# A change to a kernel

A Trainium2 kernel in Tile. Each change is traced through the code before it is run; then its result is given, and at the end why.

## The inputs

From the reference program:

~~~python
D_MODEL = 1024
BATCH = 1
SEQ = 512
DEPTH = 1
CHUNK = 128
RET_HEADS = 4
RET_DK = 128
RET_DV = 256
RET_QK_W = RET_HEADS * RET_DK
RET_V_W = RET_HEADS * RET_DV
SGU_GROUPS = 4
SGU_W = 1024
SGU_GW = SGU_W // SGU_GROUPS
D_FF = 2816
CONV_W = 3
ROPE_BASE = 10000.0
EPS = 1e-6
IN_SPLITS = (RET_QK_W, RET_QK_W, RET_V_W, RET_V_W, SGU_W, SGU_W, D_MODEL, D_MODEL)
IN_W = sum(IN_SPLITS)
HEAD_DIM = 64
A_HEADS = 8
A_KV_HEADS = 2
IDX_HEADS = 8
IDX_DIM = 64
TOPK_MAX = 256
B_HEADS = 8
B_KV_HEADS = 2
WINDOW = 128
Q_BLOCK = 128
D_FF_2 = 4 * D_MODEL
ROPE_THETA = 10000.0
RMS_EPS = 1e-6
LN_EPS = 1e-6
A_Q = A_HEADS * HEAD_DIM
A_KV = A_KV_HEADS * HEAD_DIM
IDX_Q = IDX_HEADS * IDX_DIM
B_Q = B_HEADS * HEAD_DIM
B_KV = B_KV_HEADS * HEAD_DIM
SPLIT_SIZES = (A_Q, A_KV, A_KV, IDX_Q, IDX_DIM, IDX_HEADS, B_Q, B_KV, B_KV, D_MODEL, D_MODEL)
D_IN = sum(SPLIT_SIZES)
_drawn_inputs = setup_inputs
def setup_inputs(seed=0):
    out = dict(first_inputs(seed))
    for name, value in second_inputs(seed + 1).items():
        if name != "x":
            out[name + "_2"] = value
    return out
def setup_inputs(seed=0):
    import zlib
    import numpy as np
    out = dict(_drawn_inputs(seed))
    spreads = {}
    factors = {'sgu_ln_b': 3.733,
     'b_spatial': 4.121,
     'conv_b': 3.042,
     'attn_norm_w_2': 8.0,
     'idx_k_norm_w_2': 8.0,
     'idx_k_norm_b_2': 8.0,
     'sinks_2': 41.012,
     'mlp_norm_w_2': 4.093,
     'final_norm_w_2': 8.05}
    for name, (base, spread) in spreads.items():
        noise = np.random.default_rng([zlib.crc32(name.encode()), seed]).standard_normal(out[name].shape)
        drawn = base * np.exp(spread * noise) if base else spread * noise
        out[name] = __import__('jax').numpy.asarray(drawn.astype(out[name].dtype))
    for name, factor in factors.items():
        out[name] = (out[name] * factor).astype(out[name].dtype)
    return out
~~~

## The kernel

This version passes the check below.

~~~python
from contextlib import ExitStack
import concourse.bass as bass
import concourse.tile as tile
from concourse import mybir
from concourse._compat import with_exitstack
F32 = mybir.dt.float32
F32R = mybir.dt.float32r
AF = mybir.ActivationFunctionType
ALU = mybir.AluOpType
AX = mybir.AxisListType
PSUM = bass.MemoryType.PSUM
P = 128
T = 512
NT = 4
D = 1024
KD = 8
EPS = 1e-6
FF1 = 2816
NEG = -3.0e38
CUT = -3.2e38
GONE = -3.4e38
MASKED = -1.0e30
NB_RAW = 3
NB_SPLIT = 5
LEAD = 3
LAG_N, LAG_T, LAG_V = 0.5, 1, 1
SWA_EVERY = 0.75
TOP_EVERY = 0.4
ATT_EVERY = 0.7
COLS = [
    ("sgu_ln_g", 8), ("sgu_ln_b", 8),
    ("conv_w0", 44), ("conv_w1", 44), ("conv_w2", 44), ("conv_b", 44),
]
COL_OFF = {}
_o = 0
for _n, _w in COLS:
    COL_OFF[_n] = _o
    _o += _w
NCOLS = _o
ROWS = [
    ("g_pre_mix", 1024), ("g_post_mix", 1024), ("g_pre_ffn", 1024), ("g_post_ffn", 1024),
    ("attn_norm_w_2", 1024), ("mlp_norm_w_2", 1024), ("final_norm_w_2", 1024), ("b_spatial", 512),
    ("idx_k_norm_w_2", 64), ("idx_k_norm_b_2", 64), ("sinks_2", 8), ("ret_decay_logit", 8),
]
ROW_OFF = {}
_o = 0
for _n, _w in ROWS:
    ROW_OFF[_n] = (_o, _w)
    _o += _w
NROWS = _o
class Weave:
    def __init__(self):
        self.tasks = []
        self.cur = 1.0
        self.inside = False
    def spawn(self, gen, lag=0):
        t = {"gen": gen, "cd": lag, "done": False}
        self.tasks.append(t)
        return t
    def run(self, gen):
        t = self.spawn(gen)
        self._step(t)
        if not self.inside:
            t["cd"] += self.cur
        return t
    def _step(self, t):
        try:
            t["cd"] += next(t["gen"])
        except StopIteration:
            t["done"] = True
            self.tasks.remove(t)
    def tick(self, w=1.0):
        self.inside = True
        for t in list(self.tasks):
            if t["done"]:
                continue
            t["cd"] -= w
            while t["cd"] <= 1e-6 and not t["done"]:
                self._step(t)
        self.inside = False
    def finish(self, ts):
        if isinstance(ts, dict):
            ts = [ts]
        while any(not t["done"] for t in ts):
            self.tick(0.5)
@with_exitstack
def tile_kernel(
    ctx: ExitStack,
    tc: tile.TileContext,
    x_in, cols_in, rows_in, wsp_in, tabs1_in, tabs2_in,
    w_in, w_ret_o, w_sgu_o, w_out, w_up, w_down,
    w_in_2, w_branch_a_2, w_branch_b_2, w_out_2, w_up_2, w_down_2,
    out,
):
    nc = tc.nc
    ctx.enter_context(tc.manual_schedule())
    const = ctx.enter_context(tc.tile_pool(name="const", bufs=1))
    gpool = ctx.enter_context(tc.tile_pool(name="gpool", bufs=2))
    small = ctx.enter_context(tc.tile_pool(name="small", bufs=48))
    big = ctx.enter_context(tc.tile_pool(name="big", bufs=13))
    wraw = ctx.enter_context(tc.tile_pool(name="wraw", bufs=NB_RAW))
    wsplit = ctx.enter_context(tc.tile_pool(name="wsplit", bufs=NB_SPLIT))
    tp = ctx.enter_context(tc.tile_pool(name="tp", bufs=3))
    tp2 = ctx.enter_context(tc.tile_pool(name="tp2", bufs=9))
    pp = ctx.enter_context(tc.tile_pool(name="pp", bufs=8, space=PSUM))
    wv = Weave()
    def bigt(shape, name, dt=F32):
        return big.tile(shape, dt, tag="big", name=name)
    def tmp(shape, name, dt=F32):
        return tp.tile(shape, dt, tag="t4", name=name)
    def tmp2(shape, name, dt=F32):
        return tp2.tile(shape, dt, tag="t2", name=name)
    def ps(name="ps"):
        return pp.tile([P, 512], F32, tag="ps", name=name)
    def sm(w, name):
        return small.tile([P, 16], F32, tag="sm", name=name)[:, :w]
    def split(hi, lo, src, eng=None):
        nc.scalar.activation(hi, src, AF.Copy)
        (eng or nc.vector).tensor_tensor(lo, src, hi.bitcast(F32), ALU.subtract)
    plan = []
    def a_units(src, c0, nf):
        return [(src, 0, KD, c0 + f * P, P) for f in range(nf)]
    def b_units(src, c0, ncol=512):
        nk = 1024 // ncol
        return [(src, k0, min(nk, KD - k0), c0, ncol) for k0 in range(0, KD, nk)]
    def down_units(src, K):
        return [(src, k0, 2, c * 512, 512) for k0 in range(0, K, 2) for c in range(2)]
    plan += a_units(w_in, 3072, 8)
    plan += b_units(w_in, 4096) + b_units(w_in, 4608)
    plan += b_units(w_in, 0) + b_units(w_in, 512)
    plan += a_units(w_sgu_o, 0, 8)
    plan += b_units(w_in, 1024) + b_units(w_in, 1536)
    plan += a_units(w_in, 2048, 8)
    plan += a_units(w_in, 6144, 8)
    plan += a_units(w_in, 5120, 8)
    plan += a_units(w_ret_o, 0, 8)
    plan += down_units(w_out, KD)
    for f in range(22):
        plan += a_units(w_up, f * P, 1) + a_units(w_up, FF1 + f * P, 1)
    plan += down_units(w_down, 22)
    plan += b_units(w_in_2, 768, 256) + b_units(w_in_2, 1024, 328)
    plan += b_units(w_in_2, 1352) + b_units(w_in_2, 1864, 256)
    plan += b_units(w_in_2, 0) + b_units(w_in_2, 512, 256)
    plan += a_units(w_in_2, 3144, 8)
    plan += [(w_branch_b_2, 0, 4, c * 256, 256) for c in range(4)]
    plan += a_units(w_in_2, 2120, 8)
    plan += [(w_branch_a_2, 0, 4, c * 256, 256) for c in range(4)]
    plan += down_units(w_out_2, KD)
    plan += a_units(w_up_2, 0, 32)
    plan += down_units(w_down_2, 32)
    class Stream:
        def __init__(self):
            self.raw, self.ready = {}, {}
            self.n_dma = self.n_hi = self.n_split = self.n_taken = self.n_done = 0
            self.eng = nc.vector
        def pump(self, limit=NB_RAW):
            while self.n_dma < len(plan) and self.n_dma - self.n_split < limit:
                src, k0, nk, c0, ncol = plan[self.n_dma]
                t = wraw.tile([P, nk, ncol], F32, tag="wr", name="wr")
                nc.sync.dma_start(
                    out=t,
                    in_=src[k0 * P:(k0 + nk) * P, c0:c0 + ncol].rearrange("(k p) n -> p k n", p=P))
                self.raw[self.n_dma] = t
                self.n_dma += 1
        def flush(self):
            while self.n_split < self.n_hi:
                i = self.n_split
                hi, lo = self.ready[i]
                self.eng.tensor_tensor(lo, self.raw.pop(i), hi.bitcast(F32), ALU.subtract)
                self.n_split += 1
                self.pump()
        def advance(self, lead):
            self.flush()
            while (self.n_hi < self.n_dma and self.n_hi - self.n_done < NB_SPLIT
                   and self.n_hi < self.n_taken + lead):
                _, _, nk, _, ncol = plan[self.n_hi]
                hi = wsplit.tile([P, nk, ncol], F32R, tag="wh", name="wh")
                lo = wsplit.tile([P, nk, ncol], F32R, tag="wl", name="wl")
                nc.scalar.activation(hi, self.raw[self.n_hi], AF.Copy)
                self.ready[self.n_hi] = (hi, lo)
                self.n_hi += 1
        def take(self, unit):
            assert plan[self.n_taken] == unit, (self.n_taken, plan[self.n_taken][1:], unit[1:])
            i = self.n_taken
            self.n_taken += 1
            if i >= self.n_hi:
                self.advance(0)
            if i >= self.n_split:
                self.flush()
            return self.ready.pop(i)
        def done(self, n=1):
            self.n_done += n
    W = Stream()
    def tick(w=1.0):
        W.advance(LEAD)
        wv.tick(w)
    def mm(q, lhs, rhs, start, stop):
        nc.tensor.matmul(q, lhs[0], rhs[0], start=start, stop=False)
        nc.tensor.matmul(q, lhs[0], rhs[1], start=False, stop=False)
        nc.tensor.matmul(q, lhs[1], rhs[0], start=False, stop=stop)
    class Act:
        def __init__(self, name, K):
            n = (K + 3) // 4
            self.hi = [bigt([P, 4, T], name + "h", F32R) for _ in range(n)]
            self.lo = [bigt([P, 4, T], name + "l", F32R) for _ in range(n)]
        def at(self, k, a, b):
            return self.hi[k // 4][:, k % 4, a:b], self.lo[k // 4][:, k % 4, a:b]
    def wslice(u, k, a, b):
        return u[0][:, k, a:b], u[1][:, k, a:b]
    def dense_a(units, act, evac, first=0, K=KD, pend=None):
        fi = 0
        held = []
        w = K / KD
        if pend:
            wv.finish(pend[:2])
        for un in units:
            u = W.take(un)
            for f in range(un[4] // P):
                q = ps()
                if len(held) < first:
                    wv.cur = w / 2
                    for k in range(K):
                        mm(q[:, :256], wslice(u, k, f * P, (f + 1) * P), act.at(k, 0, 256),
                           k == 0, k == K - 1)
                    held.append((u, q))
                    tick(w / 2)
                    if len(held) == first:
                        wv.finish(pend)
                        for u_, q_ in held:
                            for k in range(K):
                                mm(q_[:, 256:], wslice(u_, k, 0, P), act.at(k, 256, T),
                                   k == 0, k == K - 1)
                            W.done()
                            evac(fi, q_)
                            fi += 1
                            tick(w / 2)
                    continue
                wv.cur = 0.5
                for k in range(K):
                    mm(q, wslice(u, k, f * P, (f + 1) * P), act.at(k, 0, T), k == 0, k == K - 1)
                    if k == 3 and K == 8:
                        tick(0.5)
                if f == un[4] // P - 1:
                    W.done()
                evac(fi, q)
                fi += 1
                tick(0.5)
    def dense_b(units, act, evac):
        dense_bs([(units, evac)], act, [(0, 1, 2, 3)])
    def dense_bs(chunks, act, groups, pend=None):
        us = {}
        for gi, g in enumerate(groups):
            for ci, (units, evac) in enumerate(chunks):
                qs = {}
                for i, un in enumerate(units):
                    ncol = un[4]
                    if gi == 0:
                        us[ci, i] = W.take(un)
                    wv.cur = un[2] * max(ncol, 256) / 2048
                    for t in g:
                        if i == 0:
                            qs[t] = ps()
                            if pend:
                                wv.finish(pend[t])
                        for k in range(un[2]):
                            mm(qs[t][:, :ncol], act.at(un[1] + k, t * P, (t + 1) * P),
                               wslice(us[ci, i], k, 0, ncol), un[1] + k == 0, un[1] + k == KD - 1)
                        if i == len(units) - 1:
                            evac(t, qs[t])
                        if t % 2 == 1 and t != g[-1]:
                            tick(wv.cur)
                    if gi == len(groups) - 1:
                        W.done()
                    tick(wv.cur)
    def down(src, K, act_pair, finish):
        units = down_units(src, K)
        q2 = [[ps(), ps()] for _ in range(NT)]
        n = K // 2
        tail = []
        for kp in range(n):
            a = act_pair(kp)
            for c in range(2):
                u = W.take(units[2 * kp + c])
                if kp >= n - 2:
                    tail.append((kp, c, a, u))
                    continue
                for t in range(NT):
                    for k in range(2):
                        mm(q2[t][c], a(k, t * P, (t + 1) * P), wslice(u, k, 0, 512),
                           kp == 0 and k == 0, False)
                W.done()
                wv.cur = 1.0
                tick()
        for t in range(NT):
            for c in range(2):
                for kp, c_, a, u in tail:
                    if c_ != c:
                        continue
                    for k in range(2):
                        mm(q2[t][c], a(k, t * P, (t + 1) * P), wslice(u, k, 0, 512),
                           False, kp == n - 1 and k == 1)
                if t == NT - 1:
                    W.done(2)
                tick(0.5)
                wv.cur = 0
                finish(t, c, q2[t])
    def rows(name):
        o, w = ROW_OFF[name]
        return bass.AP(tensor=rows_in.tensor, offset=rows_in.offset + o, ap=[[0, P], [1, w]])
    def gload(name, eng=None):
        t = gpool.tile([P, D], F32, tag="g", name="g")
        (eng or nc.gpsimd).dma_start(out=t, in_=rows(name))
        nc.vector.tensor_scalar(t, t, 32.0, None, op0=ALU.mult)
        return t
    def col(name, i, n=1):
        o = COL_OFF[name] + i
        return cols[:, o:o + n]
    run = wv.run
    nhalf = const.tile([P, 1], F32, name="nhalf")
    nc.vector.memset(nhalf, -0.5)
    junk = const.tile([P, D], mybir.dt.bfloat16, name="junk")
    nc.scalar.activation(junk[:, 0:1], nhalf, AF.Gelu_apprx_tanh)
    x0 = [bigt([P, 2, D], "x0") for _ in range(2)]
    def load_x(t):
        nc.sync.dma_start(out=x0[t // 2][:, t % 2, :], in_=x_in[t * P:(t + 1) * P, :])
    load_x(0)
    g_pre = gload("g_pre_mix", nc.scalar)
    cols = const.tile([P, NCOLS], F32, name="cols")
    nc.scalar.dma_start(out=cols, in_=cols_in)
    load_x(1)
    W.pump(1)
    load_x(2)
    load_x(3)
    W.pump()
    wsp = const.tile([P, 512], F32, tag="wsp", name="wsp")
    nc.sync.dma_start(out=wsp, in_=wsp_in)
    tabs1 = const.tile([P, NT, 192], F32, tag="tabs", name="tabs1")
    nc.sync.dma_start(out=tabs1, in_=tabs1_in.rearrange("(t p) c -> p t c", p=P))
    dec = const.tile([P, 8], F32, name="dec")
    nc.sync.dma_start(out=dec, in_=rows("ret_decay_logit"))
    idxn = const.tile([P, 2, 64], F32, name="idxn")
    nc.sync.dma_start(out=idxn[:, 0, :], in_=rows("idx_k_norm_w_2"))
    nc.sync.dma_start(out=idxn[:, 1, :], in_=rows("idx_k_norm_b_2"))
    sinkb = const.tile([P, 8], F32, name="sinkb")
    nc.sync.dma_start(out=sinkb, in_=rows("sinks_2"))
    ident = const.tile([P, P], F32, name="ident")
    nc.gpsimd.memset(ident, 0.0)
    nc.gpsimd.affine_select(ident, ident, [[-1, P]], ALU.not_equal, 1.0, 0, 1)
    warm = ps()
    for _ in range(14):
        nc.tensor.transpose(warm[:, :P], ident, ident)
    ones = tmp2([P, P], "ones")
    nc.vector.memset(ones, 1.0)
    rb = tmp([P, 2, 512], "rb")
    nc.gpsimd.dma_start(out=rb[:, 1, :], in_=rows("b_spatial"))
    def rpow(src, eps, name):
        r = sm(1, name)
        nc.gpsimd.tensor_scalar(r, src, eps, None, op0=ALU.add)
        nc.gpsimd.tensor_tensor(r, r, nhalf, ALU.pow)
        return r
    def rms(xt):
        ss = sm(1, "ss")
        nc.scalar.activation(junk, xt, AF.Square, accum_out=ss)
        return rpow(ss, D * EPS, "rstd")
    def norm_T(t, xt, g, dst, lag=0.5):
        r = rms(xt)
        yield lag
        xn = tmp([P, D], "xn")
        nc.vector.scalar_tensor_tensor(xn, xt, r, g, ALU.mult, ALU.mult)
        yield lag
        for half in range(2):
            q = ps()
            for i in range(4):
                k = half * 4 + i
                nc.tensor.transpose(q[:, i * P:(i + 1) * P], xn[:, k * P:(k + 1) * P], ident)
            sl = slice(t * P, (t + 1) * P)
            split(dst.hi[half][:, :, sl], dst.lo[half][:, :, sl], q.rearrange("p (a b) -> p a b", a=4))
    def transposes(q, src, n):
        for i in range(n):
            nc.tensor.transpose(q[:, i * P:(i + 1) * P], src[:, i * P:(i + 1) * P], ident)
    def rope(q, dst, H, hf, cos, sin, grouped=False):
        n = H * 2 * hf
        v = q[:, :n].rearrange("p (h s c) -> p h s c", h=H, s=2)
        ta, tb = tmp2([P, n], "rope"), tmp2([P, n], "rope")
        a, b = (i.rearrange("p (h s c) -> p h s c", h=H, s=2) for i in (ta, tb))
        nc.vector.tensor_tensor(a, v, cos[:, None, None, :].to_broadcast([P, H, 2, hf]), ALU.mult)
        for s in range(2):
            nc.vector.tensor_tensor(
                b[:, :, s, :], v[:, :, 1 - s, :],
                sin[:, s, :][:, None, :].to_broadcast([P, H, hf]), ALU.mult)
        if grouped:
            a, b = (i.rearrange("p (g j c) -> p g j c", g=2, j=4) for i in (ta, tb))
            dst = dst.rearrange("p (j g) s c -> p g j (s c)", g=2)
        nc.gpsimd.tensor_tensor(dst, a, b, ALU.add)
    def post_norm(t, q, g):
        ss = sm(2, "ss2")
        nc.scalar.activation(junk[:, :512], q[0], AF.Square, accum_out=ss[:, 0:1])
        yield 99
        nc.scalar.activation(junk[:, :512], q[1], AF.Square, accum_out=ss[:, 1:2])
        s1 = sm(1, "ss1")
        nc.gpsimd.tensor_tensor(s1, ss[:, 0:1], ss[:, 1:2], ALU.add)
        r = rpow(s1, D * EPS, "rstd2")
        y = tmp([P, D], "y")
        for c in range(2):
            sl = slice(c * 512, (c + 1) * 512)
            nc.vector.scalar_tensor_tensor(y[:, sl], q[c], r, g[:, sl], ALU.mult, ALU.mult)
            eng = (nc.gpsimd, nc.vector)[c]
            eng.tensor_tensor(xrow(t)[:, sl], xrow(t)[:, sl], y[:, sl], ALU.add)
        yield 0.5
    def post_chain(norms, t, c, q, g, g_next, dst):
        if c == 0:
            def chain():
                yield from post_norm(t, q, g)
                yield from norm_T(t, xrow(t), g_next, dst)
            norms.append(run(chain()))
        else:
            norms[t]["cd"] = 0
            wv._step(norms[t])
            norms[t]["cd"] += wv.cur
    hT = Act("hT", KD)
    norms = [run(norm_T(t, x0[t // 2][:, t % 2, :], g_pre, hT)) for t in range(2)]
    W.advance(1)
    wv.finish(norms)
    W.advance(2)
    norms += [run(norm_T(t, x0[t // 2][:, t % 2, :], g_pre, hT)) for t in range(2, NT)]
    uT = [bigt([P, 4, T], "uT") for _ in range(2)]
    dense_a(a_units(w_in, 3072, 8), hT,
            lambda f, q: nc.scalar.activation(uT[f // 4][:, f % 4, :], q, AF.Gelu_apprx_tanh),
            first=4, pend=norms)
    z = [bigt([P, 2, D], "z") for _ in range(2)]
    znorms = []
    def zrow(t):
        return z[t // 2][:, t % 2, :]
    def z_norm(t):
        st = sm(12, "bn")
        for i in range(2):
            nc.vector.bn_stats(st[:, i * 6:(i + 1) * 6], zrow(t)[:, i * 512:(i + 1) * 512])
        mv = sm(2, "mv")
        nc.vector.bn_aggr(mv, st.rearrange("p (a b) -> p a b", a=2))
        r = rpow(mv[:, 1:2], EPS, "rz")
        yield 0.5
        nc.vector.tensor_scalar(zrow(t), zrow(t), mv[:, 0:1], r, op0=ALU.subtract, op1=ALU.mult)
    state = {}
    def sgu():
        q = ps()
        nc.tensor.matmul(q, ones, wsp, start=True, stop=True)
        nc.scalar.activation(rb[:, 0, :], q, AF.Copy)
        sguT = Act("sgu", 8)
        state["sgu"] = sguT
        ad = tmp([P, 8, P], "ad")
        for ci in range(8):
            g = ci // 2
            nc.vector.scalar_tensor_tensor(
                ad[:, ci, :], rb[:, 0, g * P:(g + 1) * P], col("sgu_ln_b", ci),
                rb[:, 1, g * P:(g + 1) * P], ALU.mult, ALU.add)
        yield 9.5
        wv.finish(znorms)
        ys = []
        def sp(ci):
            split(sguT.hi[ci // 4][:, ci % 4, :], sguT.lo[ci // 4][:, ci % 4, :], ys[ci])
        for ci in range(8):
            g = ci // 2
            q = ps()
            for n in range(NT):
                nc.tensor.matmul(
                    q[:, n * P:(n + 1) * P], zrow(n)[:, ci * P:(ci + 1) * P], wsp[:, g * P:(g + 1) * P],
                    start=True, stop=True)
            y = tmp2([P, T], "sg")
            nc.vector.scalar_tensor_tensor(
                y.rearrange("p (a b) -> p a b", a=4), q.rearrange("p (a b) -> p a b", a=4),
                col("sgu_ln_g", ci), ad[:, ci, :][:, None, :].to_broadcast([P, 4, P]),
                ALU.mult, ALU.add)
            nc.gpsimd.tensor_tensor(y, uT[ci // 4][:, ci % 4, :], y, ALU.mult)
            ys.append(y)
            yield 0.5
            if ci:
                sp(ci - 1)
        sp(7)
    sgu_task = run(sgu())
    for c in range(2):
        def ev(t, q, c=c):
            nc.scalar.activation(zrow(t)[:, c * 512:(c + 1) * 512], q, AF.Gelu_apprx_tanh)
            if c == 1:
                znorms.append(run(z_norm(t)))
        dense_b(b_units(w_in, 4096 + c * 512), hT, ev)
    lg = const.tile([P, 8], F32, name="lg")
    dd = None
    def log_gamma():
        na = sm(8, "d1")
        nc.vector.tensor_scalar(na, dec, -1.0, None, op0=ALU.mult)
        nc.vector.tensor_tensor(na, na, dec, ALU.min)
        e = sm(8, "d2")
        nc.scalar.activation(e, na, AF.Exp)
        s = sm(8, "d3")
        nc.vector.tensor_scalar(s, e, 2.0, None, op0=ALU.add)
        nc.vector.reciprocal(s, s)
        nc.vector.tensor_tensor(s, s, e, ALU.mult)
        s2 = sm(8, "d4")
        nc.vector.tensor_tensor(s2, s, s, ALU.mult)
        p = sm(8, "d5")
        nc.vector.tensor_scalar(p, s2, 1.0 / 17, None, op0=ALU.mult)
        for n in (15, 13, 11, 9, 7, 5, 3):
            nc.vector.scalar_tensor_tensor(p, p, 1.0 / n, s2, ALU.add, ALU.mult)
        nc.vector.scalar_tensor_tensor(p, p, 1.0, s, ALU.add, ALU.mult)
        nc.vector.tensor_scalar(lg, dec, 0.0, None, op0=ALU.min)
        nc.vector.scalar_tensor_tensor(lg, p, -2.0, lg, ALU.mult, ALU.add)
    def decay(hd):
        dd = tmp([P, 896], "dd")
        nc.gpsimd.iota(dd, [[1, 896]], base=-384, channel_multiplier=-1,
                       allow_small_or_imprecise_dtypes=True)
        a = tmp([P, 896], "arg")
        nc.vector.tensor_scalar(a, dd, 0.0, lg[:, 4 + hd:5 + hd], op0=ALU.min, op1=ALU.mult)
        nc.vector.tensor_scalar(dd, dd, 0.0, lg[:, hd:hd + 1], op0=ALU.max, op1=ALU.mult)
        nc.vector.tensor_tensor(a, dd, a, ALU.subtract)
        nc.scalar.activation(a, a, AF.Exp)
        return a
    qT = bigt([P, 4, T], "qT")
    def ret_rope(q, t, dst):
        tb = tmp2([P, 4, 2, 64], "rq")
        rope(q, tb, 4, 64, tabs1[:, t, 0:64], tabs1[:, t, 64:192].rearrange("p (s c) -> p s c", s=2))
        yield 1
        q2 = ps()
        transposes(q2, tb.rearrange("p h s c -> p (h s c)"), 4)
        nc.scalar.activation(
            dst[:, :, t * P:(t + 1) * P], q2.rearrange("p (a b) -> p a b", a=4), AF.Copy)
    ropes = []
    dense_b(b_units(w_in, 0), hT, lambda t, q: ropes.append(run(ret_rope(q, t, qT))))
    kT = bigt([P, 4, T], "kT")
    dense_b(b_units(w_in, 512), hT, lambda t, q: ropes.append(run(ret_rope(q, t, kT))))
    wv.finish(sgu_task)
    sguT = state["sgu"]
    M = [bigt([P, 4, T], "M") for _ in range(2)]
    def m(f):
        return M[f // 4][:, f % 4, :]
    dense_a(a_units(w_sgu_o, 0, 8), sguT, lambda f, q: nc.vector.tensor_copy(m(f), q))
    v = [bigt([P, 2, D], "v") for _ in range(2)]
    for c in range(2):
        dense_b(b_units(w_in, 1024 + c * 512), hT,
                lambda t, q, c=c: nc.scalar.activation(
                    v[t // 2][:, t % 2, c * 512:(c + 1) * 512], q, AF.Copy))
    wv.finish(ropes)
    gT = [bigt([P, 4, T], "gT") for _ in range(2)]
    def gt(f):
        return gT[f // 4][:, f % 4, :]
    log_gamma()
    dense_a(a_units(w_in, 2048, 8), hT, lambda f, q: nc.scalar.activation(gt(f), q, AF.Silu))
    def retention(hd):
        U = decay(hd)
        yield 1
        sT = [tmp2([P, T], "sT") for _ in range(4)]
        for mc in range(4):
            q = ps()
            nc.tensor.matmul(q, kT[:, hd, mc * P:(mc + 1) * P], qT[:, hd, :], start=True, stop=True)
            o = 384 - 128 * mc
            nc.vector.scalar_tensor_tensor(
                sT[mc], q, float(P) ** -0.5, U[:, o:o + T], ALU.mult, ALU.mult)
        yield 1
        qs, rs, mvs = [], [], []
        for n2 in range(2):
            q = ps()
            for j in range(2):
                n = n2 * 2 + j
                for mc in range(4):
                    nc.tensor.matmul(
                        q[:, j * 256:(j + 1) * 256], sT[mc][:, n * P:(n + 1) * P],
                        v[mc // 2][:, mc % 2, hd * 256:(hd + 1) * 256], start=(mc == 0), stop=(mc == 3))
            for j in range(2):
                qq = q[:, j * 256:(j + 1) * 256]
                st = sm(6, "bnr")
                nc.vector.bn_stats(st, qq)
                mv = sm(2, "mvr")
                nc.vector.bn_aggr(mv, st[:, None, :])
                qs.append(qq)
                mvs.append(mv)
                rs.append(rpow(mv[:, 1:2], EPS, "rr"))
        yield 1
        ob = [tmp2([P, 2, 256], "ob") for _ in range(2)]
        for n in range(4):
            nc.vector.tensor_scalar(ob[n // 2][:, n % 2, :], qs[n], mvs[n][:, 0:1], rs[n],
                                    op0=ALU.subtract, op1=ALU.mult)
        yield 1
        for c in range(2):
            q = ps()
            for n in range(NT):
                nc.tensor.transpose(q[:, n * P:(n + 1) * P], ob[n // 2][:, n % 2, c * P:(c + 1) * P], ident)
            f = hd * 2 + c
            nc.vector.tensor_tensor(gt(f), q, gt(f), ALU.mult)
    rets = [wv.spawn(retention(hd), lag=1 + 3 * hd) for hd in range(4)]
    def ev(f, q):
        s = tmp2([P, T], "sig")
        nc.scalar.activation(s, q, AF.Sigmoid)
        nc.gpsimd.tensor_tensor(m(f), m(f), s, ALU.mult)
    dense_a(a_units(w_in, 6144, 8), hT, ev)
    aT = [bigt([P, 4, T], "aT")]
    dense_a(a_units(w_in, 5120, 4), hT,
            lambda f, q: nc.scalar.activation(aT[0][:, f, :], q, AF.Sigmoid))
    wv.finish(rets)
    aT.append(bigt([P, 4, T], "aT"))
    oT_ = Act("osT", 8)
    def os_split(f):
        split(oT_.hi[f // 4][:, f % 4, :], oT_.lo[f // 4][:, f % 4, :], gt(f))
    def ev(f, q):
        nc.scalar.activation(aT[1][:, f, :], q, AF.Sigmoid)
        os_split(2 * f)
        os_split(2 * f + 1)
    dense_a(a_units(w_in, 5120 + 512, 4), hT, ev)
    mT = Act("mT", 8)
    def ev(f, q):
        a = aT[f // 4][:, f % 4, :]
        nc.vector.tensor_tensor(a, a, q, ALU.mult)
        nc.vector.tensor_tensor(a, m(f), a, ALU.add)
        split(mT.hi[f // 4][:, f % 4, :], mT.lo[f // 4][:, f % 4, :], a)
    g_post = gload("g_post_mix")
    g_ffn = gload("g_pre_ffn")
    dense_a(a_units(w_ret_o, 0, 8), oT_, ev)
    xs = [bigt([P, 2, D], "xs") for _ in range(2)]
    def xrow(t):
        return xs[t // 2][:, t % 2, :]
    for t in range(NT):
        nc.gpsimd.dma_start(out=xrow(t), in_=x_in[t * P:(t + 1) * P, :])
    h2T = Act("h2T", KD)
    norms = []
    def fin(t, c, q2):
        post_chain(norms, t, c, q2, g_post, g_ffn, h2T)
    down(w_out, KD, lambda kp: lambda k, a, b: mT.at(2 * kp + k, a, b), fin)
    def lazy(get, n):
        made = {}
        def make(kp):
            if kp < n and kp not in made:
                s = bigt([P, 2, 2, T], "ls", F32R)
                for k in range(2):
                    split(s[:, 0, k, :], s[:, 1, k, :], get(2 * kp + k))
                made[kp] = lambda k, a, b: (s[:, 0, k, a:b], s[:, 1, k, a:b])
        def pair(kp):
            make(kp)
            make(kp + 1)
            return made[kp]
        pair.make = make
        return pair
    act = [bigt([P, 4, T], "act") for _ in range(6)]
    hid = {}
    lz = lazy(lambda k: act[k // 4][:, k % 4, :], 11)
    def conv(f, q):
        fa, side = f // 2, f % 2
        if side == 0:
            hid[fa] = [tmp2([P, T], "hid") for _ in range(2)]
        o = hid[fa][side]
        f = fa + 22 * side
        nc.scalar.activation(o, q, AF.Identity, bias=col("conv_b", f), scale=col("conv_w1", f))
        nc.vector.scalar_tensor_tensor(
            o[:, 1:], q[:, :T - 1], col("conv_w0", f), o[:, 1:], ALU.mult, ALU.add)
        nc.vector.scalar_tensor_tensor(
            o[:, :T - 1], q[:, 1:], col("conv_w2", f), o[:, :T - 1], ALU.mult, ALU.add)
        if side == 1:
            a, b = hid.pop(fa)
            nc.scalar.activation(a, a, AF.Gelu_apprx_tanh)
            nc.gpsimd.tensor_tensor(act[fa // 4][:, fa % 4, :], a, b, ALU.mult)
            if fa == 18:
                lz.make(0)
    units = []
    for f in range(22):
        units += a_units(w_up, f * P, 1) + a_units(w_up, FF1 + f * P, 1)
    dense_a(units, h2T, conv, first=4, pend=norms)
    g_post1 = gload("g_post_ffn")
    g_att = gload("attn_norm_w_2")
    state = {}
    norms = []
    def fin(t, c, q2):
        if t == 0 and c == 0:
            state["hT2"] = Act("hT2", KD)
        post_chain(norms, t, c, q2, g_post1, g_att, state["hT2"])
    down(w_down, 22, lz, fin)
    hT2 = state["hT2"]
    tabs2 = const.tile([P, NT, 96], F32, tag="tabs", name="tabs2")
    nc.gpsimd.dma_start(out=tabs2, in_=tabs2_in.rearrange("(t p) c -> p t c", p=P))
    causal = const.tile([P, P], F32, name="causal")
    nc.gpsimd.memset(causal, 0.0)
    nc.gpsimd.affine_select(causal, causal, [[-1, P]], ALU.is_ge, NEG, 0, 1)
    band = const.tile([P, 256], F32, name="band")
    nc.gpsimd.memset(band, 0.0)
    nc.gpsimd.affine_select(band, band, [[-1, 256]], ALU.is_ge, MASKED, 128, 1)
    nc.gpsimd.affine_select(band, band, [[1, 256]], ALU.is_gt, MASKED, 0, -1)
    iqT, bqT, aqT = None, None, None
    keys = gpool.tile([P, 2, T], F32, tag="g", name="keys")
    ikT, bkT = keys[:, 0, :], keys[:, 1, :]
    vb = gpool.tile([P, NT, P], F32, tag="g", name="vb")
    wk_t = bigt([P, 2048], "work")
    work = wk_t[:, 0:1152]
    akT = wk_t[:, 1152:1664]
    iw = wk_t[:, 1664:1696].rearrange("p (t c) -> p t c", t=NT)
    va = const.tile([P, NT, P], F32, tag="wsp", name="va")
    vab = [va, vb]
    woff = [None, 0, 256, 640]
    def cs(t):
        return tabs2[:, t, 0:32], tabs2[:, t, 32:96].rearrange("p (s c) -> p s c", s=2)
    def q_rope(q, t, dst, scale, grouped):
        n = dst.shape[1]
        tb = tmp2([P, 2 * n, 2, 32], "rq2")
        cos, sin = cs(t)
        rope(q, tb, 2 * n, 32, cos, sin, grouped)
        yield 1
        q2 = ps()
        transposes(q2, tb.rearrange("p h s c -> p (h s c)"), n)
        nc.scalar.activation(
            dst[:, :, t * P:(t + 1) * P], q2[:, :n * P].rearrange("p (a b) -> p a b", a=n), AF.Copy,
            scale=scale)
    def kv(q, t, dst, vdst):
        nc.scalar.activation(vdst[:, t, :], q[:, P:2 * P], AF.Copy)
        tb = tmp2([P, 2, 2, 32], "rk2")
        cos, sin = cs(t)
        rope(q, tb, 2, 32, cos, sin)
        yield 1
        q2 = ps()
        transposes(q2, tb.rearrange("p h s c -> p (h s c)"), 1)
        nc.vector.tensor_copy(dst[:, t * P:(t + 1) * P], q2[:, :P])
    def ikw(q, t):
        nc.vector.tensor_scalar(iw[:, t, :], q[:, 64:72], (8.0 ** -0.5) * (64.0 ** -0.5), None, op0=ALU.mult)
        st = sm(6, "bnr")
        nc.vector.bn_stats(st, q[:, :64])
        mv = sm(2, "mvr")
        nc.vector.bn_aggr(mv, st[:, None, :])
        r = rpow(mv[:, 1:2], EPS, "rr")
        kk = tmp2([P, 5, 64], "ik")
        nc.vector.tensor_scalar(kk[:, 0, :], q[:, :64], mv[:, 0:1], r, op0=ALU.subtract, op1=ALU.mult)
        nc.vector.tensor_tensor(kk[:, 0, :], kk[:, 0, :], idxn[:, 0, :], ALU.mult)
        nc.vector.tensor_tensor(kk[:, 0, :], kk[:, 0, :], idxn[:, 1, :], ALU.add)
        cos, sin = cs(t)
        v = kk[:, 0, :].rearrange("p (s c) -> p s c", s=2)
        a = kk[:, 1, :].rearrange("p (s c) -> p s c", s=2)
        b = kk[:, 2, :].rearrange("p (s c) -> p s c", s=2)
        nc.vector.tensor_tensor(a, v, cos[:, None, :].to_broadcast([P, 2, 32]), ALU.mult)
        for s in range(2):
            nc.vector.tensor_tensor(b[:, s, :], v[:, 1 - s, :], sin[:, s, :], ALU.mult)
        nc.vector.tensor_tensor(
            kk[:, 3:5, :], kk[:, 1:2, :].to_broadcast([P, 2, 64]),
            kk[:, 2:3, :].to_broadcast([P, 2, 64]), ALU.add)
        yield 2
        q2 = ps()
        transposes(q2, kk[:, 3:5, :].rearrange("p a b -> p (a b)"), 1)
        nc.vector.tensor_copy(ikT[:, t * P:(t + 1) * P], q2[:, :P])
    def indexer(t):
        n = (t + 1) * P
        d = t * P
        wk = work[:, woff[t]:woff[t] + n]
        for hd in range(8):
            q = ps()
            lo = (hd % 2) * 64
            nc.tensor.matmul(q[:, :n], iqT[lo:lo + 64, hd // 2, t * P:(t + 1) * P], ikT[lo:lo + 64, :n],
                             start=True, stop=True)
            s = tmp2([P, T], "relu")
            nc.scalar.activation(s[:, :n], q[:, :n], AF.Relu)
            wt = iw[:, t, hd:hd + 1]
            if hd == 0:
                nc.vector.tensor_scalar(wk[:, :d], s[:, :d], wt, None, op0=ALU.mult)
                nc.vector.scalar_tensor_tensor(wk[:, d:], s[:, d:n], wt, causal, ALU.mult, ALU.add)
            else:
                nc.vector.scalar_tensor_tensor(wk, s[:, :n], wt, wk, ALU.mult, ALU.add)
            if hd % 2 == 1:
                yield 0.5
    kept = {0}
    def top_keys(t):
        wk = work[:, woff[t]:woff[t] + (t + 1) * P]
        for rnd in range(16):
            m8 = sm(8, "m8")
            nc.vector.max(m8, wk)
            nc.vector.match_replace(wk, m8, wk, GONE)
            yield TOP_EVERY
        nc.vector.tensor_scalar(wk, wk, CUT, MASKED, op0=ALU.is_gt, op1=ALU.mult)
        kept.add(t)
    def attend(br, t, j, put):
        g = j // 2
        qT, kT = ((aqT, akT), (bqT, bkT))[br]
        k0 = 0 if br == 0 else max(0, t - 1)
        nk = t + 1 - k0
        n = nk * P
        if br == 0:
            mask = band[:, P:] if t == 0 else work[:, woff[t]:woff[t] + n]
        else:
            mask = band[:, 256 - n:]
        if n > 256:
            pr = [tmp2([P, T], "pr") for _ in range(2)]
        else:
            pp_ = tmp2([P, 2, 256], "pr")
            pr = [pp_[:, i, :] for i in range(2)]
        mx = sm(2, "mx")
        for i in range(2):
            hd = 2 * j + i
            q = ps()
            lo = (hd // 4) * 64
            nc.tensor.matmul(q[:, :n], qT[lo:lo + 64, hd % 4, t * P:(t + 1) * P],
                             kT[lo:lo + 64, k0 * P:k0 * P + n], start=True, stop=True)
            nc.vector.tensor_tensor_reduce(
                pr[i][:, :n], q[:, :n], mask, 1.0, -3.0e38, ALU.add, ALU.max, mx[:, i:i + 1])
        if br == 1:
            nc.vector.tensor_tensor(mx, mx, sinkb[:, 2 * j:2 * j + 2], ALU.max)
        nm = sm(2, "nm")
        nc.vector.tensor_scalar(nm, mx, -1.0, None, op0=ALU.mult)
        sums = sm(2, "sums")
        for i in range(2):
            nc.scalar.activation(pr[i][:, :n], pr[i][:, :n], AF.Exp, bias=nm[:, i:i + 1],
                                 accum_out=sums[:, i:i + 1])
        if br == 1:
            es = sm(2, "es")
            nc.vector.tensor_tensor(es, sinkb[:, 2 * j:2 * j + 2], nm, ALU.add)
            nc.scalar.activation(es, es, AF.Exp)
        yield LAG_N
        if br == 1:
            nc.vector.tensor_tensor(sums, sums, es, ALU.add)
        rs = sm(2, "rs")
        nc.vector.reciprocal(rs, sums)
        for i in range(2):
            nc.scalar.activation(pr[i][:, :n], pr[i][:, :n], AF.Copy, scale=rs[:, i:i + 1])
        yield LAG_T
        pT = {}
        for b0 in range(0, nk, 2):
            nb = min(2, nk - b0)
            q = ps()
            for b in range(nb):
                for i in range(2):
                    s = (b * 2 + i) * P
                    nc.tensor.transpose(q[:, s:s + P], pr[i][:, (b0 + b) * P:(b0 + b + 1) * P], ident)
            o = tmp2([P, 2, 2, P], "pT")
            nc.scalar.activation(o[:, :nb].rearrange("p b i t -> p (b i t)"), q[:, :nb * 2 * P], AF.Copy)
            for b in range(nb):
                pT[b0 + b] = o[:, b]
        yield LAG_V
        q = ps()
        for i in range(2):
            for b in range(nk):
                nc.tensor.matmul(q[i * 64:(i + 1) * 64, :P], vab[br][:, k0 + b, g * 64:(g + 1) * 64],
                                 pT[b][:, i, :], start=(b == 0), stop=(b == nk - 1))
        put(j, t * P, (t + 1) * P, q[:, :P])
    class Branch:
        def __init__(self):
            self.hi, self.lo = bigt([P, 4, T], "obh", F32R), bigt([P, 4, T], "obl", F32R)
        def at(self, k, a, b):
            return self.hi[:, k, a:b], self.lo[:, k, a:b]
    def stagger(gens, every, ready=None):
        live = []
        for i, g_ in enumerate(gens):
            while ready and not ready(i):
                yield 0.5
            live.append(run(g_))
            yield every
        while any(not t["done"] for t in live):
            yield 0.5
    done = {"iq": [], "ik": [], "bq": [], "bk": [], "aq": [], "ak": []}
    iqT = bigt([P, 4, T], "iqT")
    def ev0(t, q):
        done["iq"].append(run(q_rope(q, t, iqT[:, 0:2, :], 1.0, False)))
    def ev1(t, q):
        done["iq"].append(run(q_rope(q, t, iqT[:, 2:4, :], 1.0, False)))
        done["ik"].append(run(ikw(q[:, 256:], t)))
    dense_bs([(b_units(w_in_2, 768, 256), ev0), (b_units(w_in_2, 1024, 328), ev1)], hT2,
             [(0, 1), (2, 3)], norms)
    bqT = bigt([P, 4, T], "bqT")
    def are(*names):
        return all(t["done"] for n in names for t in done[n])
    def index_all():
        while not are("iq", "ik"):
            yield 0.5
        for t in range(1, NT):
            yield from indexer(t)
        for t in range(1, NT):
            yield from top_keys(t)
    idx_task = wv.spawn(index_all())
    W.eng = nc.gpsimd
    dense_b(b_units(w_in_2, 1352), hT2,
            lambda t, q: done["bq"].append(run(q_rope(q, t, bqT, 0.125, True))))
    dense_b(b_units(w_in_2, 1864, 256), hT2,
            lambda t, q: done["bk"].append(run(kv(q, t, bkT, vab[1]))))
    aqT = bigt([P, 4, T], "aqT")
    wv.finish(done["bk"])
    ob = Branch()
    swa = wv.spawn(stagger(
        [attend(1, t, j, lambda j, a, b, q: split(ob.hi[:, j, a:b], ob.lo[:, j, a:b], q))
         for j in range(4) for t in range(NT)], SWA_EVERY))
    dense_b(b_units(w_in_2, 0), hT2,
            lambda t, q: done["aq"].append(run(q_rope(q, t, aqT, 0.125, True))))
    dense_b(b_units(w_in_2, 512, 256), hT2,
            lambda t, q: done["ak"].append(run(kv(q, t, akT, vab[0]))))
    def br_units(src):
        return [(src, 0, 4, c * 256, 256) for c in range(4)]
    Y = [bigt([P, 4, T], "Y") for _ in range(2)]
    def y(f):
        return Y[f // 4][:, f % 4, :]
    def gate(dst):
        def ev(f, q):
            nc.scalar.activation(dst[f // 4][:, f % 4, :], q, AF.Copy)
            if f % 4 == 3:
                nc.scalar.activation(dst[f // 4], dst[f // 4], AF.Sigmoid)
        return ev
    dense_a(a_units(w_in_2, 3144, 8), hT2, gate(Y))
    wv.finish([swa])
    oaT = bigt([P, 4, T], "oaT")
    att = wv.spawn(stagger(
        [attend(0, t, j, lambda j, a, b, q: nc.vector.tensor_copy(oaT[:, j, a:b], q))
         for t in range(NT) for j in range(4)], ATT_EVERY, lambda i: are("aq", "ak") and i // 4 in kept))
    dense_a(br_units(w_branch_b_2), ob, lambda f, q: nc.vector.tensor_tensor(y(f), y(f), q, ALU.mult), K=4)
    Ya = [bigt([P, 4, T], "Ya") for _ in range(2)]
    def ya(f):
        return Ya[f // 4][:, f % 4, :]
    dense_a(a_units(w_in_2, 2120, 8), hT2, gate(Ya))
    W.eng = nc.vector
    wv.finish([att, idx_task])
    oa = Branch()
    for j in range(4):
        split(oa.hi[:, j, :], oa.lo[:, j, :], oaT[:, j, :])
    state = {}
    def ev(f, q):
        if f % 4 == 0:
            state[f // 4] = bigt([P, 4, T], "mh", F32R), bigt([P, 4, T], "ml", F32R)
        nc.vector.tensor_tensor(ya(f), ya(f), q, ALU.mult)
        nc.gpsimd.tensor_tensor(ya(f), ya(f), y(f), ALU.add)
        h_, l_ = state[f // 4]
        split(h_[:, f % 4, :], l_[:, f % 4, :], ya(f))
    g_mlp = gload("mlp_norm_w_2")
    g_fin = gload("final_norm_w_2")
    dense_a(br_units(w_branch_a_2), oa, ev, K=4)
    def mix_pair(kp):
        h_, l_ = state[kp // 2]
        o = 2 * (kp % 2)
        return lambda k, a, b: (h_[:, o + k, a:b], l_[:, o + k, a:b])
    h3T = Act("h3T", KD)
    norms = []
    def fin(t, c, q2):
        sl = slice(c * 512, (c + 1) * 512)
        nc.vector.tensor_tensor(xrow(t)[:, sl], xrow(t)[:, sl], q2[c], ALU.add)
        if c:
            norms.append(run(norm_T(t, xrow(t), g_mlp, h3T)))
    down(w_out_2, KD, mix_pair, fin)
    u2 = []
    def u2at(k):
        return u2[k // 4][:, k % 4, :] if k < 28 else u2[7 + k - 28]
    def relu2(f, q):
        if f < 28 and f % 4 == 0:
            u2.append(bigt([P, 4, T], "u2"))
        elif f >= 28:
            u2.append(tmp2([P, T], "u2"))
        s = tmp2([P, T], "r2")
        nc.scalar.activation(s, q, AF.Relu)
        (nc.vector if f % 2 else nc.gpsimd).tensor_tensor(u2at(f), s, s, ALU.mult)
    dense_a(a_units(w_up_2, 0, 32), h3T, relu2, first=4, pend=norms)
    ssq = {}
    def fin(t, c, q2):
        sl = slice(c * 512, (c + 1) * 512)
        xt = xrow(t)[:, sl]
        if c == 0:
            ssq[t] = sm(2, "ss2")
        ss = ssq[t]
        nc.vector.tensor_tensor(xt, xt, q2[c], ALU.add)
        nc.scalar.activation(junk[:, :512], xt, AF.Square, accum_out=ss[:, c:c + 1])
        if c == 0:
            return
        s1 = sm(1, "ss1")
        nc.gpsimd.tensor_tensor(s1, ss[:, 0:1], ss[:, 1:2], ALU.add)
        r = rpow(s1, D * EPS, "rstd")
        o = tmp([P, D], "o")
        for c in range(2):
            sl = slice(c * 512, (c + 1) * 512)
            nc.vector.scalar_tensor_tensor(o[:, sl], xrow(t)[:, sl], r, g_fin[:, sl], ALU.mult, ALU.mult)
            (nc.sync, nc.scalar)[c].dma_start(out=out[t * P:(t + 1) * P, sl], in_=o[:, sl])
    down(w_down_2, 32, lazy(u2at, 16), fin)
_WEIGHTS = ["w_in", "w_ret_o", "w_sgu_o", "w_out", "w_up", "w_down",
            "w_in_2", "w_branch_a_2", "w_branch_b_2", "w_out_2", "w_up_2", "w_down_2"]
def _tables(dim):
    import numpy as np
    half = dim // 2
    inv = np.float32(1.0) / (np.float32(10000.0) ** (np.arange(half, dtype=np.float32) / np.float32(half)))
    ang = np.arange(T, dtype=np.float32)[:, None] * inv.astype(np.float32)[None, :]
    c, s = np.cos(ang).astype(np.float32), np.sin(ang).astype(np.float32)
    return np.ascontiguousarray(np.concatenate([c, -s, s], axis=1))
def kernel(**inputs):
    import numpy as np
    import concourse.bacc as _bacc
    import concourse.tile as _tile
    from concourse.bass_utils import run_bass_kernel_spmd as _run
    a = {k: np.asarray(v) for k, v in inputs.items()}
    a["conv_w0"], a["conv_w1"], a["conv_w2"] = a["conv_w"][0], a["conv_w"][1], a["conv_w"][2]
    cols = np.concatenate([a[n].reshape(w, P).T for n, w in COLS], axis=1)
    rows = np.concatenate([a[n].reshape(1, -1) for n, w in ROWS], axis=1)
    wsp = a["w_spatial"].transpose(2, 0, 1).reshape(P, 512)
    feed = [("x", a["x"].reshape(T, D)), ("cols", cols), ("rows", rows), ("wsp", wsp),
            ("tabs1", _tables(128)), ("tabs2", _tables(64))]
    for n in _WEIGHTS:
        w = a[n]
        feed.append((n, w.reshape(w.shape[-2:])))
    nc = _bacc.Bacc("TRN2", target_bir_lowering=False, num_devices=1)
    arrays, args = {}, []
    for name, v in feed:
        v = np.ascontiguousarray(v)
        arrays[f"in_{name}_dram"] = v
        args.append(nc.dram_tensor(f"in_{name}_dram", v.shape, mybir.dt.from_np(v.dtype),
                                   kind="ExternalInput").ap())
    args.append(nc.dram_tensor("out_0_dram", (T, D), mybir.dt.float32, kind="ExternalOutput").ap())
    with _tile.TileContext(nc) as tc:
        tile_kernel(tc, *args)
    r = _run(nc, [arrays], core_ids=[0])
    return r.results[0]["out_0_dram"].reshape(1, T, D)
~~~

## The check

Each version is built for the chip and then run in the instruction-level simulator with its race detector on. The run must end, and the outputs must be finite and agree with the reference within bounds. A version can fail by a data race, a semaphore race, a deadlock, NaN or inf, wrong values, a read of memory that it has not written, or a refusal by the build. The simulator fills memory that was never written with NaN and refuses most reads of bytes that still belong to an earlier tile. Tile gives a tile its slot at its first write; tiles of one tag take their slots in the order in which the code first writes them, while other ready work may be reordered; a deadlock over slots is found when the kernel is built.

## Change 1, to the kernel above

~~~diff
--- before.py
+++ after.py
@@ -23,7 +23,7 @@
 NB_RAW = 3
 NB_SPLIT = 5
 LEAD = 3
-LAG_N, LAG_T, LAG_V = 0.5, 1, 1
+LAG_N, LAG_T, LAG_V, LAG_O = 0.5, 1, 1, 0.5
 SWA_EVERY = 0.75
 TOP_EVERY = 0.4
 ATT_EVERY = 0.7
@@ -808,8 +808,6 @@
             nc.vector.tensor_tensor(sums, sums, es, ALU.add)
         rs = sm(2, "rs")
         nc.vector.reciprocal(rs, sums)
-        for i in range(2):
-            nc.scalar.activation(pr[i][:, :n], pr[i][:, :n], AF.Copy, scale=rs[:, i:i + 1])
         yield LAG_T
         pT = {}
         for b0 in range(0, nk, 2):
@@ -827,8 +825,15 @@
         q = ps()
         for i in range(2):
             for b in range(nk):
-                nc.tensor.matmul(q[i * 64:(i + 1) * 64, :P], vab[br][:, k0 + b, g * 64:(g + 1) * 64],
-                                 pT[b][:, i, :], start=(b == 0), stop=(b == nk - 1))
+                nc.tensor.matmul(q[:, i * 64:(i + 1) * 64], pT[b][:, i, :],
+                                 vab[br][:, k0 + b, g * 64:(g + 1) * 64], start=(b == 0), stop=(b == nk - 1))
+        o = pT[0][:, 0, :]
+        nc.vector.tensor_tensor(
+            o.rearrange("p (i c) -> p i c", i=2), q[:, :P].rearrange("p (i c) -> p i c", i=2),
+            rs[:, :, None].to_broadcast([P, 2, 64]), ALU.mult)
+        yield LAG_O
+        q = ps()
+        nc.tensor.transpose(q[:, :P], o, ident)
         put(j, t * P, (t + 1) * P, q[:, :P])
     class Branch:
         def __init__(self):
~~~

### Trace

1. The hunks in order.
 - Constants: `LAG_O = 0.5` is added to the lag line.
 - The two ACT copies `pr[i] = pr[i] * rs[:, i:i+1]` are removed, so `pr` (tag "t2") stays unnormalised and `rs` (tag "sm") is read later.
 - The PV matmul swaps operands: stationary `pT[b][:, i, :]`, moving `vab[br]...`, output `q[:, i*64:(i+1)*64]` (tag "ps").
 - A new DVE multiply writes `o = pT[0][:, 0, :]`, then come `yield LAG_O`, a second `ps()`, a PE transpose, and `put` on its result.

2. Are the shapes and values right? `pT[b]` is `o[:, b]` of a `[P, 2, 2, P]` tile, so `pT[b][:, i, :]` is [128 keys, 128 queries]. With lhsT.T @ rhs the output is [128 queries, 64]. `q[:, 0:64]` is head i=0 and `q[:, 64:128]` head i=1, both using kv head `g = j // 2` as before. The transpose gives rows i*64+c by queries, which is the old layout `q[i*64:(i+1)*64, :P]`. So `put` receives the same arrangement.

3. Is the normalisation the same number? Row `p` of `q` is a query, and `rs[:, i]` was reciprocal(sums) for the same query partition and head; for branch 1 `es` is added first. The scale is constant over keys, so dividing after the sum is equal up to rounding. Exp arguments have the maximum subtracted, so entries are at most 1 and sums at most 512 plus the sink. Values hold.

4. Do two groups in one bank disturb each other? The order is i=0, b=0..nk-1, then i=1. The `start` of i=1 clears written bits over the whole bank, but group 0 has already stopped. The Trainium skill's PSUM page says only bits are cleared, not data, and only two open groups conflict. For t=3, nk=4: starts at (0,0) and (1,0), stops at (0,3) and (1,3). Columns are disjoint and data survives.

5. Are the new operands legal? The DVE multiply takes one PSUM input `q`, one SBUF input `rs[:, :, None].to_broadcast([P, 2, 64])`, and writes fp32 SBUF. All three views are [128, 2, 64], starting at partition 0. The VectorE limit of one PSUM tensor input is kept. The transpose has fp32 `o` and fp32 `ident`, 128x128. The matmuls are fp32 on both sides, K=128, M=128, N=64.

6. Does `o` clobber anything still wanted? `pT[0][:, 0, :]` is read by matmul (i=0, b=0), which precedes the multiply. The multiply reads `q`, complete only after all matmuls. The write-after-read is inside one tile that Tile tracks, and the transpose follows the write. The name `o` is reused in the generator, but the `pT` views were already stored, and each attend has its own locals.

7. Does `rs` outlive its slot? It now lives LAG_T + LAG_V = 2.0 time units. Branch 1 writes mx, nm, sums, es, rs: 5 per 0.75, about 15 to 20 tiles; `top_keys` adds about 5. That is far under 48, and branch 0 writes fewer.

8. Can the longer life of `pT[0]` deadlock the 9 "t2" slots? Ticks during branch attention are 0.5. An attend launched at tick L writes `pr` at L, reads it in transposes at L+3 (`pT` written), does PV and multiply at L+5, and now transposes at L+6. For branch 0, t=2 and t=3 (n=384, 512) take two `pr` and two `pT` tiles each. Launches follow 0.5n >= 0.7i: i=8..15 at ticks 12, 13, 14, 16, 17, 19, 20, 21.

9. Worst launch is tick 21, where the stagger task runs before older attends. Held: `pr` of 21, 20, 19 (6), `pT` of 17 (2), `pT` of 16 (2): 10 tiles before the tick's later work. Does that close a cycle? DVE stops at the second `tensor_tensor_reduce`, awaiting a slot. PE goes on past the launch matmuls to the PV of 16, whose `pT` was written by ACT at tick 19. That PV ends the last read of its second `pT` tile, freeing one slot; only `pT[0]` must stay for the DVE multiply. 6 + 2 + 1 = 9 fits, exactly full.

10. The other launches: at tick 17, 17 and 16 hold 4, 13 holds 2, 12 keeps 1; the `pr` of 14 is freed by PE transposes that need no DVE. That is 7. At tick 14, 6 plus one each for 10 and 9 (t=1, one tile) is 8. At tick 20, 20 and 19 hold 4, 16 holds 2, and 17's `pr` is freed by PE. PSUM in these stalls holds the launch `q`, a PV `q`, up to two transpose `q`, a put `q` and a dense `q`: about 6 of 8.

11. Branch 1 beside `q_rope` is tighter than before. Swa launches fall at ticks 1, 2, 3, 5, 6, 8. In the last unit of the aq `dense_b`, t=2 and t=3 evacuate after tick 7. Held there: `pr` of 6 and 5, `pT` of 3, and newly `pT[0]` of 2, which is 4. The ropes hold tb of t=0..2 plus ta and tb of t=3, 5 more, so the GpSimd add into the last `dst` would be the tenth. What frees a slot?

12. At tick 8 PE issues the launch matmuls (`bqT`, `bkT`, PSUM only), then the transpose of launch 2. Its multiply ran on DVE at tick 7, earlier in the code, so it does not depend on the blocked GpSimd add. That transpose ends the life of `pT[0]`, and `dst` gets its slot. The kv evacuation after tick 11 repeats the pattern: launch 6 is transposed at tick 12. Both stall without a cycle, provided engines progress separately as the Trainium skill's overview describes them.

13. Do consumers wait for the extra stage? `stagger` stays alive until every attend is done, and `wv.finish([swa])` and `wv.finish([att, idx_task])` wait on it. Hence `ob` and `oaT` are complete before their dense use. The removed ACT copies had no hand-written waits; the transposes now read `pr` straight after Exp, a tracked dependency.

14. Weighing: layout, scale, bank use and operand rules close. The riskiest new access is the in-place write to `pT[0][:, 0, :]` held across `yield LAG_O`; it is closed by `nc.tensor.transpose(q[:, :P], o, ident)`, which runs on PE after the multiply and frees the tile. The remaining risk is a slot deadlock, since the nine slots fill completely at tick 21. The forecast is a pass.

Verdict before the run: it passes the check (chance of passing: 80 in 100).

### Result

The version passed the check.

## Why change 1 passed

A near version deadlocked:

~~~text
DeadlockException: Deadlock detected!
Tile pr_9253 (needed by I-9260, InstCustomDveAnt from kernel.py::792) is waiting for a slot of tag 't2' of pool 'tp2' (bufs=9); all of that tag's slots are held by pT_9225, pT_9232, pr_9024, pr_9069, pr_9150, pr_9151, pr_9203, pr_9204, pr_9252.
Tile wr_9369 (needed by I-9370, InstDMACopy from kernel.py::160) is waiting for a slot of tag 'wr' (without tag= or offset=, a tile's tag is its name) of pool 'wraw' (bufs=3); all of that tag's slots are held by wr_9119, wr_9201, wr_9290.
If the tiles on a line above must be live at the same time, raise bufs= for their tag or give some of them another tag.
  line 1001, in kernel: with _tile.TileContext(nc) as tc:
~~~

From that version to this one:

~~~diff
--- before.py
+++ after.py
@@ -828,5 +828,5 @@
                 nc.tensor.matmul(q[:, i * 64:(i + 1) * 64], pT[b][:, i, :],
                                  vab[br][:, k0 + b, g * 64:(g + 1) * 64], start=(b == 0), stop=(b == nk - 1))
-        o = pr[0][:, :P]
+        o = pT[0][:, 0, :]
         nc.vector.tensor_tensor(
             o.rearrange("p (i c) -> p i c", i=2), q[:, :P].rearrange("p (i c) -> p i c", i=2),
~~~

The tightest place is the nine "t2" slots at the launch of the last branch-0 attend. Three attends hold two `pr` tiles each (6), one holds two `pT` tiles, and the oldest still needs the tile that its multiply will overwrite. With `o = pT[0][:, 0, :]` that tile is the oldest's `pT[0]`, the fourth attend's is one of its two `pT`, and `pr` dies at the PE transposes: 6 + 2 + 1 = 9, which fits.

The near version has `o = pr[0][:, :P]`, so `pr[0]` lives on to the multiply and the later transpose. Its message lists exactly this state: pr_9150, pr_9151, pr_9203, pr_9204 and pr_9252 belong to the three newest attends. pT_9225 and pT_9232 are likely the next one's, with its `pr[0]` likely pr_9069, and pr_9024 is likely the oldest's. Those nine leave pr_9253 without a slot. I-9260 is the custom DVE instruction that waits for it, by position the second `tensor_tensor_reduce`. The multiplies that must precede the release of pr_9024 and pr_9069 come later on DVE, which `tc.manual_schedule()` keeps in the order written. The "wr" line is likely a consequence. The rule, from the message: tiles live together must fit `bufs`.

On a chip. No chip run of this version is shown, and a pass in the simulator leaves that open.

The trace in hindsight. Step 9 decided it: its 6 + 2 + 1 = 9 at tick 21 is the near version's list with pr_9069 removed, pr_9024 replaced by the oldest attend's `pT[0]`, and the waiting pr_9253 added. The result settles the slot doubts of steps 8 to 12 and the layout and scale of steps 2 and 3. The launch ticks of step 8 were taken without testing the gate `i // 4 in kept`, so they rested on a guess that the top-key rounds keep ahead; the message's tile list agrees with them. Step 10's PSUM figure, "about 6 of 8", is an estimate.

To carry over. When a change writes a result in place into a pooled tile and reads it after a further `yield`, count that tag's live tiles at the tightest launch, and check whether the chosen tile would otherwise have been freed earlier by an engine that does not stall.
